# A change to a kernel

A Trainium2 kernel in raw Bass. Each change is traced through the code before it is run; then its result is given, and at the end why.

## The inputs

From the reference program:

~~~python
D_MODEL = 1024
BATCH = 1
SEQ = 256
DEPTH = 2
N_MIXERS = 4
N_META = 16
Q_BLOCK = 128
EPS = 1e-6
POOL_WINDOWS = (2, 4, 8, 16)
N_POOL_GROUPS = len(POOL_WINDOWS)
POOL_GROUP = D_MODEL // N_POOL_GROUPS
N_HEADS = 16
HEAD_DIM = D_MODEL // N_HEADS
MLA_HEADS = 16
MLA_Q_RANK = 384
MLA_KV_RANK = 256
MLA_NOPE = 64
MLA_ROPE = 32
MLA_V = 64
ROPE_THETA = 10000.0
D_FF = ((-(-8 * D_MODEL // 3) + 255) // 256) * 256
DEPTH_2 = 1
GRID_W = 64
CTX_LEN = 256
HEAD_DIM_2 = 64
NA_HEADS = 8
NA_WIDTH = NA_HEADS * HEAD_DIM_2
NA_WIN_H = 8
NA_WIN_W = 16
HY_WIDTH = D_MODEL // 2
HY_ORDER = 2
HY_SHORT = 3
HY_EMB = 33
HY_BANDS = (HY_EMB - 1) // 2
HY_FFN = 64
HY_FAST_DECAY = 0.3
HY_SLOW_DECAY = 1.5
HY_TARGET = 1e-2
HY_FILTER_SCALE = 0.008
HY_PROJ = (HY_ORDER + 1) * HY_WIDTH
FFN_HIDDEN = -(-(8 * D_MODEL) // (3 * 256)) * 256
N_MOD = 6
RMS_EPS = 1e-6
NEG_INF = -1e30
IN_WIDTH = 3 * NA_WIDTH + HY_PROJ + 2 * D_MODEL
_drawn_inputs = setup_inputs
def setup_inputs(seed=0):
    out = dict(first_inputs(seed))
    for name, value in second_inputs(seed + 1).items():
        if name != "x":
            out[name + "_2"] = value
    return out
def setup_inputs(seed=0):
    import zlib
    import numpy as np
    out = dict(_drawn_inputs(seed))
    spreads = {}
    factors = {'norm_mix': 2.685,
     'norm_ffn': 3.273,
     'pool_scale': 3.194,
     'final_norm': 2.719,
     'norm1_g_2': 8.0,
     'norm2_g_2': 31.6,
     'na_rpb_2': 64.0,
     'hy_conv_b_2': 8.0,
     'hy_sin_freq_2': 8.0,
     'final_g_2': 7.871}
    for name, (base, spread) in spreads.items():
        noise = np.random.default_rng([zlib.crc32(name.encode()), seed]).standard_normal(out[name].shape)
        drawn = base * np.exp(spread * noise) if base else spread * noise
        out[name] = __import__('jax').numpy.asarray(drawn.astype(out[name].dtype))
    for name, factor in factors.items():
        out[name] = (out[name] * factor).astype(out[name].dtype)
    return out
~~~

## The kernel

This version passes the check below. Parts that the changes do not touch are left out, as marked.

~~~python
import math
from contextlib import ExitStack
import numpy as np
from concourse import mybir
from concourse.alu_op_type import AluOpType as ALU
F32 = mybir.dt.float32
F32R = mybir.dt.float32r
ACT = mybir.ActivationFunctionType
D = 1024
KT = 8
T0 = 272
T1 = 256
NMETA = 16
NF = 22
EPS = 1e-6
# ... lines 16 to 18 left out
         ("final_norm", 8), ("norm1_g", 8), ("norm2_g", 8), ("final_g", 8), ("b_ada", 48),
         ("conv_w", 36), ("conv_b", 12), ("hy_b1", 1), ("hy_b2", 1), ("hy_freq", 1))
VCOL, NVEC = {}, 0
# ... lines 22 to 29 stand in the diff
PI_LO = float(np.float32(2 * math.pi - 6.28125 - float(np.float32(2 * math.pi - 6.28125))))
ROUND = 1.5 * 2.0 ** 23
def constants():
# ... lines 33 to 49 stand in the diff
    t = np.arange(T1)
    inv = f32(10000.0) ** (-np.arange(16, dtype=f32) / f32(16))
    pos = np.where((d // 32 == 0)[:, None], t[None, :] // 64, t[None, :] % 64).astype(f32)
    ang = pos * inv[d % 16][:, None]
    sign = np.where(d % 32 < 16, -1.0, 1.0)[:, None]
    o = {"rope": np.concatenate([np.cos(ang), np.sin(ang) * sign], axis=1).astype(f32)}
# ... lines 56 to 61 left out
    o["hy_z"] = np.ascontiguousarray(np.concatenate([lin, np.cos(bands * w), np.sin(-bands * w)], axis=1).T.astype(f32))
# ... lines 63 to 75 left out
    return np.ascontiguousarray(np.concatenate([x.transpose(0, 2, 1, 3) for x in halves], axis=1).reshape(8, 128, 384))
# ... lines 77 to 88 left out
NRAW, NSPLIT, LENT, SLOT = 6, 8, 5, 1024
# ... lines 90 to 128 left out
    slot, before, had = [], [], {}
# ... lines 130 to 139 left out
def build(nc, T):
    ctx = ExitStack()
    ctx.enter_context(nc.allow_low_precision(reason="float32r halves of exactly split float32 operands"))
    WORDS = 52800
    psum = ctx.enter_context(nc.psum_tensor("psum", [128, 8, 512], F32))
    spans, mem, memr = [], [], []
    def place(tensors, off, n, p0, p1):
        k = max(i for i, s in enumerate(spans) if s <= off)
        assert off + n <= (spans + [WORDS])[k + 1]
        return tensors[k][p0:p1, off - spans[k]:off - spans[k] + n]
    def f(off, n, p0=0, p1=128):
        return place(mem, off, n, p0, p1)
    def r(off, n, p0=0, p1=128):
        return place(memr, off, n, p0, p1)
    def rf(off, n, p0=0, p1=128):
        return r(off, n, p0, p1).bitcast(F32)
# ... lines 156 to 158 left out
        def take(self, n):
            o = self.at
            self.at += n
            assert self.at <= self.limit, (self.at, self.limit)
            return o
    top = Area(0, WORDS)
# ... lines 165 to 171 stand in the diff
    SQT = [top.take(T0), top.take(T0)]
    HID2 = top.take(512)
    GC, GA2, FN2, G2N = (top.take(8) for _ in range(4))
    SCR = top.at
    spans += [RAW, HI, H, SCR]
    for tensors, name, dtype in ((memr, "memr", F32R), (mem, "mem", F32)):
        with ExitStack() as held:
            for k, s0 in enumerate(spans):
                tensors.append(held.enter_context(
                    nc.sbuf_tensor(f"{name}{k}", [128, (spans + [WORDS])[k + 1] - s0], dtype)))
            if tensors is mem:
                ctx.push(held.pop_all())
# ... lines 184 to 193 stand in the diff
    FFN_LIMIT = SILC
    FN = (T0, T1, T1)
    FN0 = (0, NMETA, NMETA)
# ... lines 197 to 200 left out
    FTMP = [[[fa[i].take(FN[i]) for _ in range(4)] for _ in range(2)] for i in range(3)]
    FCOL = [fa[2].take(2) for _ in range(2)]
    sb = Area(SCR, FFN_LIMIT)
    QH, QL = [sb.take(256) for _ in range(2)], [sb.take(256) for _ in range(2)]
    KH, KL = [sb.take(T0) for _ in range(2)], [sb.take(T0) for _ in range(2)]
    TQ, TK, TV = sb.take(256), sb.take(T0), [sb.take(T0) for _ in range(2)]
    VH, VL, VM = ([sb.take(256) for _ in range(2)], [sb.take(256) for _ in range(2)], [sb.take(128) for _ in range(2)])
    Z1 = 192
    ZN = Z1 + T0
    BETA, KEEP, LATER, ATT = ([sb.take(ZN + 1) for _ in range(2)] for _ in range(4))
# ... lines 211 to 213 left out
    CTX, RC, CU = ex.take(8 * T1), ex.take(T1), [ex.take(T1) for _ in range(2)]
    SQA2, SQT2 = ex.take(T1), [ex.take(T1) for _ in range(2)]
# ... lines 216 to 227 left out
    VCH, VCL, VXH, VXL = (z5.take(2 * 512) for _ in range(4))
    PX = [z5.take(512) for _ in range(4)]
    TMP = [z5.take(T1) for _ in range(4)] + [RSTD]
# ... lines 231 to 243 left out
    YB, YHYH, YHYL = PM, W3R, W3R + 1024
    GATE = [TMP[m] if m < 4 else (PTH, PTL)[(m - 4) // 8] + T1 * ((m - 4) % 8) for m in range(16)]
    MH, ML = A2H, A2L
# ... lines 247 to 253 stand in the diff
        return f(H + i * T0 + n0, n)
    def a_hi(i, n0=0, n=T0):
# ... lines 256 to 263 stand in the diff
        return r(o, 256).rearrange("p (h q) -> p h q", h=2)
    def both(view, o, width, col):
        return view(o, 2 * width).rearrange("p (t c) -> p t c", t=2)[:, :, col:col + 128]
    def column(view, o):
        return view(o, KT * T0).rearrange("p (k t) -> p k t", k=KT)[:, :, T1:T1 + 1]
    def sem(name):
        return ctx.enter_context(nc.semaphore(name))
    def sems(names):
        return [sem(n) for n in names.split()]
    raw_in = [sem(f"raw_in{i}") for i in range(NRAW)]
    htok_in = [sem(f"htok_in{i}") for i in range(3)]
    nb_in = [sem(f"nb_in{i}") for i in range(2)]
    (cst_in, band_in, vec_in, h_in, c_in, ctx_in, fz_in, tables_in, w3_in, dft_in, decay_in,
     out_done) = sems("cst_in band_in vec_in h_in c_in ctx_in fz_in tables_in w3_in dft_in decay_in out_done")
    w_hi, w_lo, w_lo_pool, w_freed, kv_freed, ada_done, adac_done = sems(
        "w_hi w_lo w_lo_pool w_freed kv_freed ada_done adac_done")
    pre_dve, pre_act, pre_pool, x_hi, x_lo = sems("pre_dve pre_act pre_pool x_hi x_lo")
    band_mm, p_hi, p_lo, pool_mm, h_new = sems("band_mm p_hi p_lo pool_mm h_new")
    n_hi, n_lo, sq_prod, sq_done, sq_last, ms_mm, root_done, rstd_done = sems(
        "n_hi n_lo sq_prod sq_done sq_last ms_mm root_done rstd_done")
    gate_ev, up_ev, silu_done, prod_done, hid_hi, hid_lo, silc_done = sems(
        "gate_ev up_ev silu_done prod_done hid_hi hid_lo silc_done")
    q_ev, k_ev, v_ev, qk_hi, k_lo = sems("q_ev k_ev v_ev qk_hi k_lo")
    vt_mm, vt_hi, vt_lo, sc_mm, mask_done, sig_done, scan_done, att_done, sb_clear = sems(
        "vt_mm vt_hi vt_lo sc_mm mask_done sig_done scan_done att_done sb_clear")
    turn_mm, at_hi, at_lo, av_mm, o_hi, o_lo = sems("turn_mm at_hi at_lo av_mm o_hi o_lo")
    fil_mm, fil_dve, fil_act = sems("fil_mm fil_dve fil_act")
    c_u, c_hi, c_lo, sq2_prod, sq2_done = sems("c_u c_hi c_lo sq2_prod sq2_done")
    cx_mm, kc_hi, kc_lo, v_cp, vr_mm, vr_hi, vr_lo, fin_mm, fin_act, fin_dve = sems(
        "cx_mm kc_hi kc_lo v_cp vr_mm vr_hi vr_lo fin_mm fin_act fin_dve")
    mod_done, x2_u, x2_hi, x2_lo, k_cp, rope_dve, kx_hi, kx_lo, h_fin = sems(
        "mod_done x2_u x2_hi x2_lo k_cp rope_dve kx_hi kx_lo h_fin")
    q_cp, qn_hi, qn_lo, qr_hi, qr_lo, pad_zero, h_cp, conv_done, ht_mm, u_hi, u_lo, x1_cp = sems(
        "q_cp qn_hi qn_lo qr_hi qr_lo pad_zero h_cp conv_done ht_mm u_hi u_lo x1_cp")
    nb_zero, nb_done, ns_mm, ns_least, ns_exp, ns_norm, nt_mm, pt_hi, pt_lo, na_mm, yn_hi, yn_lo, gate_act = sems(
        "nb_zero nb_done ns_mm ns_least ns_exp ns_norm nt_mm pt_hi pt_lo na_mm yn_hi yn_lo gate_act")
    table_hi, table_lo, fl_mm, fl_dve, pm_hi, sp_mm, ks_done = sems(
        "table_hi table_lo fl_mm fl_dve pm_hi sp_mm ks_done")
    dt_mm, dt_dve, y_hi, back_mm, back_dve, back_hi = sems(
        "dt_mm dt_dve y_hi back_mm back_dve back_hi")
    ma_mm, mg_dve, mg_pool, m_hi, m_lo, sh_dve, sh_act, sh_lo = sems(
        "ma_mm mg_dve mg_pool m_hi m_lo sh_dve sh_act sh_lo")
    gain_act, end_mm, end_act, end_dve, end_out = sems("gain_act end_mm end_act end_dve end_out")
    tiles, entries = weight_tiles(T)
    slot, before = slots()
# ... lines 309 to 333 left out
    def tensor(pe):
# ... lines 335 to 351 left out
        def heads(out, qh, ql, kh, kl, n):
            for k, (a, b) in enumerate(((qh, kh), (qh, kl), (ql, kh))):
# ... lines 354 to 357 left out
        def tr(out, in_, p=128):
            return pe.transpose(out, in_, ident[0:p, 0:p])
# ... lines 360 to 362 left out
        def product(out, d, xh, xl, kts=range(KT), at=0):
            wh, wl = w_of(d)
            for kt in kts:
                last = mm3(out, r(wh + 128 * (kt - at), 128), r(wl + 128 * (kt - at), 128), xh(kt), xl(kt), kt == 0, kt == KT - 1)
# ... lines 367 to 382 stand in the diff
            for src, at, n in ((0, 16, 144), (2, 144, 128)):
                mm(pb(b, n, at=at), x(XH, src, 128), r(BH + 144 * g, n), False, False)
                last = mm(pb(b, n, at=at), x(XL, src, 128), r(BH + 144 * g, n), False, src == 2)
            last.then_inc(band_mm, 1)
        def pool_mix(g):
            wh, wl = weights(W_POOL + g)
            pe.wait_ge(p_lo, 2 * g + 2)
            for m in range(2):
                b = bank(("pm", 2 * g + m), h_new, 2 * g + m + 1)
                for k in range(2):
                    o = 256 * k + 128 * m
                    last = mm3(pb(b, T0), r(wh + o, 128), r(wl + o, 128), a_hi(2 * g + k), a_lo(2 * g + k), k == 0, k == 1)
                last.then_inc((pool_mm, w_freed)[m], 1)
        pe.wait_ge(pre_pool, 1)
# ... lines 397 to 414 stand in the diff
            d, n = W_FFN[i] + 2 * m, FNA[i]
            pairs = (("g", d, gate_ev), ("u", d + 1, up_ev))
# ... lines 417 to 547 left out
        for m in range(2, NF):
            gate_up(1, m)
            if m == 13:
# ... lines 551 to 554 left out
                mm(pb(b, T1), ones, f(SQT[1], T1), False, True).then_inc(ms_mm, 1)
            if m == 15:
                pe.wait_ge(fz_in, 48)
# ... lines 558 to 588 left out
        for i in range(KT):
            gemm(W_KV + i, ("cx", i), kc_lo if i < 4 else v_cp, i % 4 + 1, ctx_hi, ctx_lo, (c_lo, 1)).then_inc(cx_mm, 1)
            if i == 0:
# ... lines 592 to 595 left out
                mm(pb(b1, T1), ones, f(SQT[1], T1), False, True).then_inc(fin_mm, 1)
                pe.wait_ge(sq2_done, 8)
                mm(pb(b2, T1), ones, f(SQA2, T1), True, False)
                mm(pb(b2, T1), ones, f(SQT2[1], T1), False, True).then_inc(fin_mm, 1)
# ... lines 600 to 803 left out
    def vector(dve):
        place = [0]
        def low_halves(end):
            while place[0] <= entry_of[min(end, W_END) - 1]:
# ... lines 808 to 810 left out
                if kind == "tile":
                    if x >= POOL_LO:
                        n, (oh, ol) = tiles[x][1], w_of(x)
                        dve.wait_ge(w_hi, x + 1)
                        dve.tensor_tensor(r(ol, n), raw(e), rf(oh, n), ALU.subtract).then_inc(w_lo, 1)
                    continue
                dve.wait_ge(raw_in[e % NRAW], 16 * (e // NRAW + 1))
                dve.wait_ge(silc_done, 1)
                if x:
                    dve.wait_ge(ada_done, x)
                if x < 16:
                    dve.tensor_tensor_reduce(out=f(JUNK, 1024), in0=raw(e), in1=f(SILC + 1024, 1024), scale=1.0, scalar=0.0,
                                             op0=ALU.mult, op1=ALU.add, accum_out=f(MODC + x, 1)).then_inc(adac_done, 1)
                    dve.wait_ge(adac_done, x + 1)
                dve.tensor_tensor_reduce(out=f(JUNK, 1024), in0=raw(e), in1=f(SILC, 1024), scale=1.0, scalar=0.0,
# ... lines 826 to 831 stand in the diff
            n = ROWS[i][1]
            row = f(HTOK + D * i, D, 0, n)
# ... lines 834 to 850 stand in the diff
                                     ALU.mult, ALU.subtract).then_inc(p_lo, 1)
        def pool_add(g):
            for m in range(2):
                j = 2 * g + m
                dve.wait_ge(*((pool_mm, g + 1) if m == 0 else freed[W_POOL + g]))
                if j == 0:
                    dve.wait_ge(h_in, 16)
                dve.scalar_tensor_tensor(hx(j), pb(bank_of["pm", j], T0), vec("pool_scale", j), hx(j),
                                         ALU.mult, ALU.add).then_inc(h_new, 1)
        def norm_low(s, i, gain, n0, n):
            dve.wait_ge(n_hi, KT * s + i + 1)
            dve.scalar_tensor_tensor(a_lo(i, 0, n), hx(i, n0, n), gain, rf(AH + i * T0, n),
                                     ALU.mult, ALU.subtract).then_inc(n_lo, 1)
# ... lines 864 to 880 stand in the diff
            n, base, shift = FN[i], W_FFN[i], i == 2
            def finish(m):
                dve.wait_ge(hid_hi, NF * i + m + 1)
                minus(r(HL[i] + m * n, n), f(FTMP[i][m % 2][3], n), rf(HH[i] + m * n, n)).then_inc(hid_lo, 1)
# ... lines 885 to 957 left out
        def qk_low(p):
# ... lines 959 to 963 left out
            minus(r(KL[k], T0), f(TK, T0), rf(KH[k], T0)).then_inc(k_lo, 1)
        def v_low(p):
            k, b = p % 2, bank_of["vt", p]
            dve.wait_ge(vt_hi, 3 * p + 3)
            minus(r(VL[k], 256), pb(b, 256), rf(VH[k], 256)).then_inc(vt_lo, 1)
            minus(r(VM[k], 128, 64, 80), pb(b, 128, 0, 16, at=256), rf(VM[k], 128, 0, 16)).then_inc(vt_lo, 1)
        def sticks(p):
            dve.wait_ge(sc_mm, p + 1)
            for h in range(2):
                b = bank_of["s", p, h]
                for o, n in ((16, Z1 - 16), (Z1 + 144, 128)):
                    dve.tensor_tensor(pb(b, n, at=o), pb(b, n, at=o), f(CST + C_TRI, n), ALU.add).then_inc(mask_done, 1)
# ... lines 976 to 982 left out
        def turned_low(p):
            dve.wait_ge(at_hi, 4 * p + 1)
            minus(r(AL1, 512), pb(bank_of["t1", p]), rf(AH1, 512)).then_inc(at_lo, 1)
            dve.wait_ge(at_hi, 4 * p + 2)
            minus(r(AL2, 256), pb(bank_of["t2", p], 256), rf(AH2, 256)).then_inc(at_lo, 1)
            dve.wait_ge(at_hi, 4 * p + 4)
            minus(r(AM, 512, 32, 48), pb(bank_of["tm", p], 512, 0, 16), rf(AM, 512, 0, 16)).then_inc(at_lo, 1)
        def out_low(p):
            for h in range(2):
                p0, p1 = 64 * h, 64 * h + 64
                dve.wait_ge(o_hi, 2 * p + 2)
                minus(r(OL + 256 * p, 256, p0, p1), pb(bank_of["av", p], 256, p0, p1, at=256 * h),
                      rf(OH + 256 * p, 256, p0, p1)).then_inc(o_lo, 1)
# ... lines 996 to 1021 left out
        def filter_layer(n, bias):
# ... lines 1023 to 1029 left out
            dve.tensor_scalar(K, K, ROUND, None, ALU.subtract, ALU.bypass).then_inc(fil_dve, 1)
# ... lines 1031 to 1035 left out
        def beside(m):
# ... lines 1037 to 1049 left out
            if m == 18:
                filter_layer(1, "hy_b2")
                dve.memset(rf(HID2, 512), 0.0).then_inc(fil_dve, 1)
                dve.wait_ge(fil_act, 3)
                minus(r(HID2 + T1, T1, 0, 64), f(FH, T1, 0, 64), rf(HID2, T1, 0, 64)).then_inc(fil_dve, 1)
        def context(m):
            u = f(CU[m % 2], T1)
            if m == 0:
                dve.wait_ge(rstd_done, 4)
                dve.wait_ge(mod_done, 3)
                dve.wait_ge(ctx_in, 16)
# ... lines 1061 to 1064 left out
            dve.scalar_tensor_tensor(a_lo(m, 0, T1), u, f(MODC + m, 1), rf(AH + m * T0, T1),
                                     ALU.add, ALU.subtract).then_inc(c_lo, 1)
# ... lines 1067 to 1080 left out
        def v_rows_low(n):
            oh, ol = ((VCH, VCL), (VXH, VXL))[n // 4]
            dve.wait_ge(vr_hi, n + 1)
            minus(both(r, ol, 512, 128 * (n % 4)), pb(bank_of["vr", n], 256).rearrange("p (t c) -> p t c", t=2),
                  both(rf, oh, 512, 128 * (n % 4))).then_inc(vr_lo, 1)
# ... lines 1086 to 1243 left out
        minus(r(W3S, 2048, 64, 128), f(W3R, 2048, 0, 64), rf(W3S, 2048, 0, 64)).then_inc(table_lo, 1)
        na_low(3)
        def matrix_low(n):
            dve.wait_ge(table_hi, n + 2)
            minus(r(MATL, 1024), f(MATR, 1024), rf(MATH, 1024)).then_inc(table_lo, 1)
        def filter_tile(n):
            c = 13 * n
            for t in range(2):
                for d in range(2):
                    dve.wait_ge(fl_mm, 4 * n + 2 * t + d + 1)
                    if n == t == d == 0:
                        dve.wait_ge(decay_in, 32)
# ... lines 1256 to 1266 left out
                dve.tensor_tensor(hb, hf, hb, ALU.subtract).then_inc(fl_dve, 1)
                c += 2
                for i, x in enumerate((pl, hb)):
                    o = PM + 2048 * i + 512 * t
                    dve.wait_ge(pm_hi, 4 * n + 2 * t + i + 1)
                    minus(r(o + 1024, 512), x, rf(o, 512)).then_inc(fl_dve, 1)
                    c += 1
        def transform(n):
            for ft in range(2):
# ... lines 1276 to 1287 left out
                dve.tensor_tensor(t1, t1, t2, ALU.subtract).then_inc(dt_dve, 1)
                dve.wait_ge(dt_dve, c + 4)
                dve.tensor_tensor(t3, t3, t4, ALU.add).then_inc(dt_dve, 1)
                for i, x in enumerate((t1, t3)):
                    o = YB + 1024 * i + 512 * ft
                    dve.wait_ge(y_hi, 4 * n + 2 * ft + i + 1)
                    minus(r(o + 2048, 512), x, rf(o, 512)).then_inc(dt_dve, 1)
# ... lines 1295 to 1312 left out
        for t in range(2):
# ... lines 1314 to 1317 left out
            minus(r(UL + 512 * t, 512), z, rf(UH + 512 * t, 512)).then_inc(back_dve, 1)
# ... lines 1319 to 1322 left out
        for j in range(4):
# ... lines 1324 to 1327 left out
            minus(r(YHYL + T1 * j, T1), z, rf(YHYH + T1 * j, T1)).then_inc(back_dve, 1)
        used(32)
        def merged_low(i):
            dve.wait_ge(m_hi, i + 1)
            minus(r(ML + T1 * i, T1), f(MRG[i % 2][0], T1), rf(MH + T1 * i, T1)).then_inc(m_lo, 1)
# ... lines 1333 to 1345 left out
        for o in (AH, AL):
            dve.memset(rf(o, KT * T0).rearrange("p (k t) -> p k t", k=KT)[:, :, T1:T1 + 2], 0.0).then_inc(sh_dve, 1)
        dve.wait_ge(sh_act, 1)
        minus(column(r, AL), f(MOD + 24, 8).rearrange("p (k t) -> p k t", t=1), column(rf, AH)).then_inc(sh_lo, 1)
# ... lines 1350 to 1366 left out
        for q in range(2):
            dve.tensor_scalar(f(DIAG + 128 * q, 128), ident, f(TOK + q, 1), float(D), ALU.mult, ALU.mult).then_inc(end_dve, 1)
# ... lines 1369 to 1374 left out
    def scalar(act):
        place = [0]
        def high_halves(end):
            while place[0] < min(end, W_END):
                d = place[0]
                e, n, (oh, ol) = entry_of[d], tiles[d][1], w_of(d)
                place[0] += 1
                act.wait_ge(raw_in[e % NRAW], 16 * (e // NRAW + 1))
                if before[d] is not None:
                    act.wait_ge(*freed[before[d]])
                if W_FFN[2] <= d < W_FFN[2] + NSPLIT - LENT:
                    act.wait_ge(m_lo, KT)
                act.activation(r(oh, n), raw(e), ACT.Copy).then_inc(w_hi, 1)
        def copy(out, in_, scale=1.0):
            return act.activation(out, in_, ACT.Copy, bias=0.0, scale=scale)
        act.wait_ge(pre_dve, 1)
        act.activation(f(SS + 9, 1), f(SS + 10, 1), ACT.Sqrt)
        n = ROWS[2][1]
        act.wait_ge(htok_in[2], 16)
        act.activation(f(XL + 2 * D, D, 0, n), f(HTOK + 2 * D, D, 0, n), ACT.Square, bias=0.0, scale=D ** -0.5,
# ... lines 1395 to 1408 stand in the diff
        def norm_high(s, h, i, gain, n0, n):
            act.wait_ge(h_new, KT * h + i + 1)
            copy(a_hi(i, 0, n), hx(i, n0, n), gain).then_inc(n_hi, 1)
        def pool_norm(g):
# ... lines 1413 to 1429 stand in the diff
            for m in range(NF):
                k, c = m % 2, NF * i + m + 1
                TT, SSL, UU, GG = FTMP[i][k]
                if m == 0:
# ... lines 1434 to 1442 stand in the diff
                act.activation(f(SSL, n), f(TT, n), ACT.Silu, bias=f(FCOL[k], 1) if shift else 0.0).then_inc(silu_done, 1)
                if 0 < m < NF - 1:
                    high_halves(base + 2 * (m + 1) + 6)
                act.wait_ge(prod_done, c)
                copy(r(HH[i] + m * n, n), f(GG, n)).then_inc(hid_hi, 1)
                if hook:
                    hook(m)
            high_halves(base + 2 * NF + 6)
            for m in range(KT):
                d = base + 2 * NF + 3 * m
                high_halves(d + 7)
                after(m)
                if hook or m != KT - 2:
                    high_halves(d + 9)
        ffn(0, 1, lambda m: norm_high(1, 1, m, vec("norm_mix1", m), 0, T0))
        def qk_high(p):
            k = p % 2
            high_halves(W_SB + 3 * (p + 1) + 6)
# ... lines 1461 to 1463 left out
            copy(r(QH[k], 256), f(TQ, 256)).then_inc(qk_hi, 1)
            act.wait_ge(k_ev, p + 1)
            copy(r(KH[k], T0), f(TK, T0)).then_inc(qk_hi, 1)
        def v_high(p):
# ... lines 1468 to 1473 left out
            copy(r(VH[k], 256), pb(b, 256)).then_inc(vt_hi, 1)
            for p0 in (0, 32):
                copy(r(VM[k], 128, p0, p0 + 16), pb(b, 128, 0, 16, at=256)).then_inc(vt_hi, 1)
# ... lines 1477 to 1484 left out
        def turned_high(p):
# ... lines 1486 to 1488 left out
            copy(r(AH1, 512), pb(bank_of["t1", p])).then_inc(at_hi, 1)
            copy(r(AH2, 256), pb(bank_of["t2", p], 256)).then_inc(at_hi, 1)
            for p0 in (0, 64):
                copy(r(AM, 512, p0, p0 + 16), pb(bank_of["tm", p], 512, 0, 16)).then_inc(at_hi, 1)
        def out_high(p):
            act.wait_ge(av_mm, p + 1)
            for h in range(2):
                p0, p1 = 64 * h, 64 * h + 64
                copy(r(OH + 256 * p, 256, p0, p1), pb(bank_of["av", p], 256, p0, p1, at=256 * h)).then_inc(o_hi, 1)
        act.wait_ge(ms_mm, 2)
        act.activation(f(SROOT, T0), pb(bank_of["ms", 2], T0), ACT.Sqrt, bias=epsc).then_inc(root_done, 1)
# ... lines 1500 to 1519 left out
        def beside(m):
            if m == 13:
                act.wait_ge(ms_mm, 4)
                act.activation(f(RC, T1), pb(bank_of["ms", 4], T1), ACT.Sqrt, bias=epsc).then_inc(root_done, 1)
# ... lines 1524 to 1526 left out
            if m == 18:
# ... lines 1528 to 1531 left out
                copy(r(HID2, T1, 0, 64), f(FH, T1, 0, 64)).then_inc(fil_act, 1)
                copy(r(HID2, T1, 64, 128), f(FH, T1, 0, 64)).then_inc(fil_act, 1)
# ... lines 1534 to 1543 left out
        for i in range(KT):
            if i == 0:
                act.wait_ge(fin_mm, 1)
                act.activation(f(SROOT, T1), pb(bank_of["fin1"], T1), ACT.Sqrt, bias=epsc).then_inc(fin_act, 1)
# ... lines 1548 to 1552 left out
            if i < 4:
                copy(r(KCH + T1 * i, T1), pb(bank_of["cx", i], T1)).then_inc(kc_hi, 1)
            else:
                if i > 5:
                    act.wait_ge(vr_mm, i - 5)
                copy(f(TMP[i % 2], T1), pb(bank_of["cx", i], T1)).then_inc(v_cp, 1)
            act.wait_ge(x2_u, i + 1)
            act.activation(r(A2H + T1 * i, T1), f(TMP[2 + i % 2], T1), ACT.Identity, bias=f(MOD + i, 1)).then_inc(x2_hi, 1)
        def k_step(p):
# ... lines 1562 to 1567 left out
            copy(f(TMP[2], T1), pb(bank_of["k5", p], T1)).then_inc(k_cp, 1)
            act.wait_ge(rope_dve, 4 * p + 4)
            copy(r(KXH + T1 * p, T1), f(TMP[4], T1)).then_inc(kx_hi, 1)
        def q_step(p):
            act.wait_ge(vr_mm, (3, 8)[p]) if p < 2 else act.wait_ge(qr_lo, p)
            act.wait_ge(*freed[mix_w(f"q{p}")])
            copy(f(TMP[0], T1), pb(bank_of["q5", p], T1), 0.125).then_inc(q_cp, 1)
# ... lines 1575 to 1577 left out
            copy(r(QN[0], T1), f(TMP[0], T1)).then_inc(qn_hi, 1)
        def q_turned(p):
            act.wait_ge(rope_dve, 16 + 4 * p + 4)
            copy(r(QR[0], T1), f(TMP[4], T1)).then_inc(qr_hi, 1)
        def v_step(p):
# ... lines 1583 to 1588 left out
            copy(f(TMP[(p + 1) % 2], T1), pb(bank_of["v5", p], T1)).then_inc(v_cp, 1)
        def h_step(j):
# ... lines 1591 to 1598 left out
            copy(f(PADB[k] + 1, T1), pb(b, T1)).then_inc(h_cp, 1)
# ... lines 1600 to 1602 left out
        def h_rows(j):
            b = pb(bank_of["ht", j], 256).rearrange("p (t c) -> p t c", t=2)
            act.wait_ge(ht_mm, j + 1)
            if j < 4:
                copy(both(r, UH, 512, 128 * j), b).then_inc(u_hi, 1)
            else:
                copy(both(f, X1T, 512, 128 * (j - 4)), b).then_inc(x1_cp, 1)
# ... lines 1610 to 1618 left out
        def weights_high(p):
# ... lines 1620 to 1623 left out
            for kt in range(4):
                act.wait_ge(nt_mm, 4 * p + kt + 1)
                copy(r(PTH + 512 * kt, 512), pb(bank_of["nt", p, kt])).then_inc(pt_hi, 1)
        def na_high(p):
            act.wait_ge(na_mm, p + 1)
            for h in range(2):
                p0, p1 = 64 * h, 64 * h + 64
                copy(r(YNH + T1 * p, T1, p0, p1), pb(bank_of["na", p], T1, p0, p1, at=T1 * h)).then_inc(yn_hi, 1)
# ... lines 1632 to 1698 left out
        act.wait_ge(w3_in, 16)
        copy(r(W3S, 2048, 0, 64), f(W3R, 2048, 0, 64)).then_inc(table_hi, 1)
        na_high(3)
        def matrix_high(n):
            act.wait_ge(dft_in, 16 * (n + 1))
            if n:
                act.wait_ge(sp_mm, 8)
            copy(r(MATH, 1024), f(MATR, 1024)).then_inc(table_hi, 1)
        def filter_tile(n):
            for t in range(2):
                for i in range(2):
# ... lines 1710 to 1713 left out
                    copy(r(PM + 2048 * i + 512 * t, 512), f(src, 512)).then_inc(pm_hi, 1)
        def spectrum(n):
            if n == 0:
                act.wait_ge(table_lo, 1)
            for ft in range(2):
                for c in range(2):
                    act.wait_ge(sp_mm, 4 * n + 2 * ft + c + 1)
                    copy(f(KS[n] + 1024 * ft + 512 * c, 512), pb(bank_of["sp", n, ft, c]), 1.0 / 256).then_inc(ks_done, 1)
        def transform(n):
            for ft in range(2):
                base = (SPARE, [PX[0], PX[2]])[ft]
                for i in range(2):
# ... lines 1726 to 1728 left out
                    copy(r(YB + 1024 * i + 512 * ft, 512), f(base[i], 512)).then_inc(y_hi, 1)
# ... lines 1730 to 1758 left out
        for t in range(2):
            act.wait_ge(back_dve, 2 * t + 1)
            act.wait_ge(dt_mm, 4)
            copy(r(UH + 512 * t, 512), f(SPARE[t], 512)).then_inc(back_hi, 1)
# ... lines 1763 to 1768 left out
        for j in range(4):
            act.wait_ge(back_dve, 2 * j + 5)
            copy(r(YHYH + T1 * j, T1), f(SPARE[j % 2] + T1 * (j // 2), T1)).then_inc(back_hi, 1)
        gate(15)
        used(32)
        def merged_high(i):
            act.wait_ge(mg_pool, i + 1)
            copy(r(MH + T1 * i, T1), f(MRG[i % 2][0], T1)).then_inc(m_hi, 1)
# ... lines 1777 to 1782 left out
        copy(column(r, AH), f(MOD + 24, 8).rearrange("p (k t) -> p k t", t=1)).then_inc(sh_act, 1)
# ... lines 1784 to 1787 left out
        def after_last(m):
# ... lines 1789 to 1794 left out
            copy(f(HG + T1 * m, T1), hx(m, NMETA, T1), vec("final_g", m)).then_inc(gain_act, 1)
        ffn(2, 5, after_last)
        act.wait_ge(end_mm, 1)
        act.activation(f(TOK, 2), pb(bank_of["end1"], 2), ACT.Sqrt, bias=epsc).then_inc(end_act, 1)
    def gpsimd(pool):
# ... lines 1800 to 1815 left out
                pool.wait_ge(sq_prod, 6 * s + i)
                pool.wait_ge(sq_done, 7 * s + i)
                pool.tensor_tensor(f(SQA, n), f(SQA, n), f(SQT[k], n), ALU.add).then_inc(sq_done, 1)
# ... lines 1819 to 1827 stand in the diff
            pool.tensor_tensor(r(ol, n), raw(entry_of[d]), rf(oh, n), ALU.subtract).then_inc(w_lo_pool, 1)
        squares(0, None, (h_new, 1, True), hx, T0)
        squares(1, (ms_mm, 1), (h_new, KT + 1, True), hx, T0)
        for o in VM:
            pool.memset(rf(o, 128), 0.0).then_inc(sb_clear, 1)
        pool.memset(rf(AM, 512), 0.0).then_inc(sb_clear, 1)
        for o in KEEP:
            pool.memset(f(o + ZN, 1), 1.0).then_inc(sb_clear, 1)
        for p in range(8):
            for h in range(2):
# ... lines 1838 to 1840 left out
                for x, (c, n) in enumerate(((0, 144), (Z1, T0))):
# ... lines 1842 to 1844 left out
        squares(3, (ms_mm, 3), (ctx_in, 16, False), lambda i: f(CTX + T1 * i, T1), T1)
# ... lines 1846 to 1876 left out
        for h in range(8):
            if h == 0:
                pool.wait_ge(tables_in, 32)
# ... lines 1880 to 1887 left out
    def sync(sp):
        place = [0]
        def raws(end):
            while place[0] <= entry_of[min(end, W_END) - 1]:
                e = place[0]
                kind, x = entries[e]
                place[0] += 1
                if e >= NRAW:
                    sp.wait_ge(*taken[e - NRAW])
# ... lines 1897 to 1910 stand in the diff
        sp.dma_start(f(CTX, 8 * T1), T["ctx"]).then_inc(ctx_in, 16)
        sp.dma_start(f(FZ, T1, 0, 33), T["hy_z"]).then_inc(fz_in, 16)
        sp.dma_start(f(FW1, 64, 0, 33), T["hy_w1"]).then_inc(fz_in, 16)
        sp.dma_start(f(FW2, 64, 0, 64), T["hy_w2"]).then_inc(fz_in, 16)
        raws(W_MIX + 4)
        sp.wait_ge(h_new, 4 * KT)
        sp.wait_ge(c_lo, KT)
        sp.dma_start(f(ROPE, 2 * T1), T["rope"]).then_inc(tables_in, 16)
        sp.dma_start(f(NMASK, 384), T["na_mask"]).then_inc(tables_in, 16)
        sp.wait_ge(nb_zero, 2)
        bias(0)
        bias(1)
        for p, end in enumerate((14, 19, 20)):
            raws(W_MIX + end)
            sp.wait_ge(ns_least, 4 * p + 4)
            bias(2 * p + 2)
            bias(2 * p + 3)
        raws(W_MIX + 23)
        sp.wait_ge(ns_mm, 8)
        sp.wait_ge(ns_least, 16)
        sp.dma_start(f(W3R, 2048, 0, 64), T["hy_w3"]).then_inc(w3_in, 16)
        sp.dma_start(f(MATR, 1024), T["dft_k"]).then_inc(dft_in, 16)
        raws(W_MIX + 24)
        sp.wait_ge(nt_mm, 16)
        sp.dma_start(f(DEC, 1024), T["decay"]).then_inc(decay_in, 16)
        sp.wait_ge(na_mm, 4)
        sp.dma_start(f(ROW, 1024, 0, 1), T["hy_bias"]).then_inc(decay_in, 16)
        sp.wait_ge(table_lo, 2)
        sp.dma_start(f(MATR, 1024), T["dft_s"]).then_inc(dft_in, 16)
        raws(W_END)
        for k, (i, n) in enumerate(OUTS):
            sp.wait_ge(end_out, k + 1)
            sp.dma_start(T["out"][:, T1 * i:T1 * (i + n)], f(HG + T1 * i, n * T1)).then_inc(out_done, 16)
        sp.wait_ge(out_done, 16 * len(OUTS))
# ... lines 1945 to 1950 left out
def layout(inp):
# ... lines 1952 to 1957 left out
        return v.reshape(-1, 128).T
    def pad(v):
# ... lines 1960 to 1966 stand in the diff
         "norm1_g": cols(g["norm1_g_2"][0]), "norm2_g": cols(g["norm2_g_2"][0]), "final_g": cols(g["final_g_2"]),
         "b_ada": cols(g["b_ada_2"][0]), "conv_w": cols(g["hy_conv_w_2"][0]), "conv_b": cols(g["hy_conv_b_2"][0]),
         "hy_b1": pad(g["hy_ffn_b1_2"][0]), "hy_b2": pad(g["hy_ffn_b2_2"][0]), "hy_freq": pad(g["hy_sin_freq_2"][0])}
    o["vecs"] = A(np.concatenate([v[n] for n, _ in _VECS], axis=1))
    o["c2"] = A(np.concatenate([g["c_2"][0], g["c_ctx_2"]]))
# ... lines 1972 to 1977 left out
    o["w_mix_o"] = A(np.concatenate([tiles(g["w_na_o_2"][0]), tiles(g["w_hy_o_2"][0])], axis=2))
# ... lines 1979 to 1990 left out
    T = {k: nc.dram_tensor("in_" + k, a.shape, F32, kind="ExternalInput").ap() for k, a in arrays.items()}
# ... lines 1992 to 1995 left out
~~~

## The check

Each version is built for the chip and then run in the instruction-level simulator with its race detector on. The run must end, and the outputs must be finite and agree with the reference within bounds. A version can fail by a data race, a semaphore race, a deadlock, NaN or inf, wrong values, a read of memory that it has not written, or a refusal by the build. The simulator fills memory that was never written with NaN and refuses most reads of bytes that still belong to an earlier tile.

## Change 1, to the kernel above

~~~diff
--- before.py
+++ after.py
@@ -22,8 +22,8 @@
 for _n, _c in _VECS:
     VCOL[_n] = NVEC
     NVEC += _c
-C_ID, C_ONE, C_EPS, C_TRI, C_POOL = 0, 128, 256, 257, 433
-NCONST = C_POOL + 4 * 144
+C_ID, C_ONE, C_TRI, NCONST = 0, 128, 256, 432
+NBAND = 4 * 144
 ROWS = ((16, 128), (0, 16), (144, 128))
 SWAP = [(i + 16) % 32 for i in range(32)]
 PI_HI, PI_MID = 6.28125, float(np.float32(2 * math.pi - 6.28125))
@@ -33,17 +33,18 @@
     c = np.zeros((128, NCONST), np.float32)
     c[:, C_ID:C_ID + 128] = np.eye(128)
     c[:, C_ONE:C_ONE + 128] = 1.0 / D
-    c[:, C_EPS] = EPS
     q, k = np.arange(128)[:, None], np.arange(176)[None, :]
     c[:, C_TRI:C_TRI + 176] = np.where(k < q, 0.0, NEG)
-    first = np.zeros((16, 4 * T0), np.float32)
+    band, first = np.zeros((128, NBAND), np.float32), np.zeros((16, 4 * T0), np.float32)
     for g, w in enumerate(WINDOWS):
         s, t = np.arange(128)[:, None], np.arange(144)[None, :]
-        c[:, C_POOL + 144 * g:C_POOL + 144 * (g + 1)] = ((t >= s) & (t < s + w)) / w - (t == s)
+        band[:, 144 * g:144 * (g + 1)] = ((t >= s) & (t < s + w)) / w - (t == s)
         s, t = np.arange(16)[:, None], np.arange(T0)[None, :]
         count = np.minimum(t + 1, w).astype(np.float32)
         first[:, T0 * g:T0 * (g + 1)] = np.where((t >= s) & (t < s + w), np.float32(1) / count, np.float32(0)) - (t == s)
-    return c, first
+    high = (first.view(np.uint32) & np.uint32(0xFFFFF000)).view(np.float32)
+    rest = np.concatenate([(first - high)[:, T0 * g:T0 * g + 16] for g in range(4)], axis=1)
+    return c, band, high, rest
 def tables():
     f32 = np.float32
     d = np.arange(128) % 64
@@ -165,7 +166,7 @@
     RAW, HI, LO = top.take(NRAW * SLOT), top.take(NSPLIT * SLOT), top.take(NSPLIT * SLOT)
     H = top.take(KT * T0)
     AH, AL = top.take(KT * T0), top.take(KT * T0)
-    CST = top.take(C_POOL)
+    CST, EPSC = top.take(NCONST), top.take(1)
     VEC = top.take(NVEC)
     MOD, MODC = top.take(48), top.take(16)
     RSTD, SROOT, SQA = top.take(T0), top.take(T0), top.take(T0)
@@ -184,10 +185,10 @@
     st = Area(SCR, WORDS)
     HTOK = st.take(3 * D)
     XH, XL = st.take(3 * D), st.take(3 * D)
-    NBAND = 4 * 144 + 4 * T0
-    BAND, BH, BL = st.take(NBAND), st.take(NBAND), st.take(4 * 16)
+    BH, BL = st.take(NBAND + 4 * T0), st.take(4 * 16)
+    XCOLS = ((0, 256), (256, 256), (512, 512))
     SS = st.take(11)
-    WARM, NWARM = st.take(512), 8
+    WARM, NWARM = st.take(512), 7
     sil = Area(WORDS - 3 * 1024, WORDS)
     SILC, JUNK = sil.take(2048), sil.take(1024)
     assert st.at <= SILC
@@ -247,7 +248,7 @@
     MRG = [[SPARE[0] + T1 * (2 + k), SPARE[1] + T1 * (2 + k)] for k in range(2)]
     TOK, DIAG = SROOT, RSTD
     OUTS = ((0, 2), (2, 2), (4, 2), (6, 1), (7, 1))
-    ident, ones, epsc = f(CST + C_ID, 128), f(CST + C_ONE, 128), f(CST + C_EPS, 1)
+    ident, ones, epsc = f(CST + C_ID, 128), f(CST + C_ONE, 128), f(EPSC, 1)
     def vec(name, i=0, p1=128):
         return f(VEC + VCOL[name] + i, 1, 0, p1)
     def hx(i, n0=0, n=T0):
@@ -256,8 +257,6 @@
         return r(AH + i * T0 + n0, n)
     def a_lo(i, n0=0, n=T0):
         return r(AL + i * T0 + n0, n)
-    def firsts(m, o, w):
-        return m(o, 4 * w, 0, 16).rearrange("p (g w) -> p g w", g=4)[:, :, 0:16]
     def pb(b, n=512, p0=0, p1=128, at=0):
         return psum[p0:p1, b, at:at + n]
     def two(o):
@@ -367,16 +366,18 @@
             return last
         def mean_square(root, s, n):
             b = bank(("ms", root), root_done, root)
+            pe.wait_ge(cst_in, 16)
             pe.wait_ge(sq_done, 7 * (s + 1))
             mm(pb(b, n), ones, f(SQA, n), True, False)
             pe.wait_ge(sq_last, s + 1)
             mm(pb(b, n), ones, f(SQT[1], n), False, True).then_inc(ms_mm, 1)
         def pooled(i):
             g = i // 2
+            pe.wait_ge(x_lo, (3, 6, 9, 9)[g])
             b = bank(("p", i), p_lo, i + 1)
             def x(half, src, n):
                 return r(half + D * src + 128 * i, 128, 0, n)
-            fb = r(BH + 4 * 144 + T0 * g, T0, 0, 16)
+            fb = r(BH + NBAND + T0 * g, T0, 0, 16)
             mm(pb(b, T0), x(XH, 1, 16), fb, True, False)
             mm(pb(b, T0), x(XL, 1, 16), fb, False, False)
             mm(pb(b, 16), x(XH, 1, 16), r(BL + 16 * g, 16, 0, 16), False, False)
@@ -397,18 +398,15 @@
         at[0] = 1
         for k in range(NWARM):
             mm(pb(0), f(WARM, 128), f(WARM, 512), True, True)
-        pe.wait_ge(pre_dve, 6)
-        pe.wait_ge(pre_pool, 2)
-        pe.wait_ge(x_lo, 3)
+        pe.wait_ge(band_in, 48)
         for i in range(4):
             pooled(i)
-        pe.wait_ge(x_lo, 6)
+        pool_mix(0)
         pooled(4)
         pooled(5)
-        pool_mix(0)
+        pool_mix(1)
         pooled(6)
         pooled(7)
-        pool_mix(1)
         pool_mix(2)
         pool_mix(3)
         def gate_up(i, m, s=None):
@@ -826,6 +824,7 @@
                                          op0=ALU.mult, op1=ALU.add, accum_out=f(MOD + x, 1)).then_inc(ada_done, 1)
         def minus(out, x, hi):
             return dve.tensor_tensor(out, x, hi, ALU.subtract)
+        dve.memset(f(EPSC, 1), EPS)
         dve.memset(f(SS, 11), 1.0).then_inc(pre_dve, 1)
         dve.wait_ge(pre_dve, 1)
         for i in range(2):
@@ -834,17 +833,14 @@
             dve.wait_ge(htok_in[i], 16)
             dve.tensor_tensor_reduce(out=f(XL + D * i, D, 0, n), in0=row, in1=row, scale=1.0 / D, scalar=0.0,
                                      op0=ALU.mult, op1=ALU.add, accum_out=f(SS + i, 1, 0, n)).then_inc(pre_dve, 1)
-        dve.wait_ge(band_in, 32)
-        dve.tensor_copy(r(BH, 4 * 144), f(BAND, 4 * 144)).then_inc(pre_dve, 1)
         dve.wait_ge(pre_act, 2)
         dve.reciprocal(f(SS + 6, 3), f(SS + 3, 3)).then_inc(pre_dve, 1)
-        dve.tensor_copy(r(BH + 4 * 144, 4 * T0, 0, 16), f(BAND + 4 * 144, 4 * T0, 0, 16)).then_inc(pre_dve, 1)
-        for half in range(2):
-            for i, (_, n) in enumerate(ROWS):
-                o = D * i + 512 * half
-                dve.wait_ge(x_hi, 3 * half + i + 1)
-                dve.scalar_tensor_tensor(r(XL + o, 512, 0, n), f(HTOK + o, 512, 0, n), f(SS + 6 + i, 1, 0, n),
-                                         rf(XH + o, 512, 0, n), ALU.mult, ALU.subtract).then_inc(x_lo, 1)
+        def scaled_low(c):
+            for i in range(3):
+                o, w, n = D * i + XCOLS[c][0], XCOLS[c][1], ROWS[i][1]
+                dve.wait_ge(x_hi, 3 * c + i + 1)
+                dve.scalar_tensor_tensor(r(XL + o, w, 0, n), f(HTOK + o, w, 0, n), f(SS + 6 + i, 1, 0, n),
+                                         rf(XH + o, w, 0, n), ALU.mult, ALU.subtract).then_inc(x_lo, 1)
         def pooled_low(i):
             dve.wait_ge(p_hi, i + 1)
             dve.scalar_tensor_tensor(a_lo(i), pb(bank_of["p", i], T0), vec("norm_mix0", i), rf(AH + i * T0, T0),
@@ -864,17 +860,24 @@
         def pool_norm(g):
             for j in (2 * g, 2 * g + 1):
                 norm_low(0, j, vec("norm_ffn0", j), 0, T0)
-        for i in range(6):
-            pooled_low(i)
+        scaled_low(0)
+        scaled_low(1)
+        pooled_low(0)
+        pooled_low(1)
+        scaled_low(2)
+        pooled_low(2)
+        pooled_low(3)
         pool_add(0)
+        pooled_low(4)
+        pooled_low(5)
+        pool_norm(0)
+        pool_add(1)
         pooled_low(6)
         pooled_low(7)
-        pool_add(1)
-        pool_norm(0)
+        pool_norm(1)
         pool_add(2)
-        pool_norm(1)
+        pool_norm(2)
         pool_add(3)
-        pool_norm(2)
         pool_norm(3)
         low_halves(W_FFN[0] + 6)
         def ffn(i, root, after, hook=None):
@@ -1395,14 +1398,12 @@
                        accum_out=f(SS + 2, 1, 0, n)).then_inc(pre_act, 1)
         act.wait_ge(pre_dve, 3)
         act.wait_ge(pre_act, 1)
-        act.wait_ge(cst_in, 16)
         act.activation(f(SS + 3, 3), f(SS, 3), ACT.Sqrt, bias=epsc).then_inc(pre_act, 1)
-        act.wait_ge(pre_dve, 5)
-        for half in range(2):
-            for i, (_, n) in enumerate(ROWS):
-                o = D * i + 512 * half
-                copy(r(XH + o, 512, 0, n), f(HTOK + o, 512, 0, n), f(SS + 6 + i, 1, 0, n)).then_inc(x_hi, 1)
-            high_halves(2 * half + 2)
+        act.wait_ge(pre_dve, 4)
+        def scaled_high(c):
+            for i in range(3):
+                o, w, n = D * i + XCOLS[c][0], XCOLS[c][1], ROWS[i][1]
+                copy(r(XH + o, w, 0, n), f(HTOK + o, w, 0, n), f(SS + 6 + i, 1, 0, n)).then_inc(x_hi, 1)
         def pooled_high(i):
             act.wait_ge(band_mm, i + 1)
             copy(a_hi(i), pb(bank_of["p", i], T0), vec("norm_mix0", i)).then_inc(p_hi, 1)
@@ -1413,17 +1414,27 @@
             act.wait_ge(*freed[W_POOL + g])
             for j in (2 * g, 2 * g + 1):
                 norm_high(0, 0, j, vec("norm_ffn0", j), 0, T0)
+        scaled_high(0)
+        high_halves(1)
+        scaled_high(1)
         act.wait_ge(vec_in, 16)
-        for i in range(4):
-            pooled_high(i)
-        high_halves(6)
+        pooled_high(0)
+        pooled_high(1)
+        high_halves(2)
+        scaled_high(2)
+        pooled_high(2)
+        pooled_high(3)
+        high_halves(4)
         pooled_high(4)
         pooled_high(5)
         pool_norm(0)
+        high_halves(5)
         pooled_high(6)
         pooled_high(7)
-        for g in range(1, 4):
-            pool_norm(g)
+        pool_norm(1)
+        high_halves(6)
+        pool_norm(2)
+        pool_norm(3)
         high_halves(W_FFN[0] + 6)
         def ffn(i, root, after, hook=None):
             n, base, shift = FN[i], W_FFN[i], i == 2
@@ -1434,9 +1445,9 @@
                     high_halves(base + 10)
                     act.wait_ge(ms_mm, root)
                     act.activation(f(SROOT, n), pb(bank_of["ms", root], n), ACT.Sqrt, bias=epsc).then_inc(root_done, 1)
-                    if i == 0:
-                        act.wait_ge(c_in, 16)
-                        act.activation(f(SILC, 2048), f(SILC, 2048), ACT.Silu).then_inc(silc_done, 1)
+                if i == 0 and m == 2:
+                    act.wait_ge(c_in, 16)
+                    act.activation(f(SILC, 2048), f(SILC, 2048), ACT.Silu).then_inc(silc_done, 1)
                 act.wait_ge(gate_ev, c)
                 if m >= 2:
                     act.wait_ge(prod_done, c - 2)
@@ -1819,9 +1830,6 @@
         def tokens(i):
             return hx(i, NMETA, T1)
         pool.memset(f(WARM, 512), 0.0).then_inc(pre_pool, 1)
-        pool.wait_ge(pre_dve, 6)
-        pool.tensor_tensor(firsts(r, BL, 16), firsts(f, BAND + 4 * 144, T0), firsts(rf, BH + 4 * 144, T0),
-                           ALU.subtract).then_inc(pre_pool, 1)
         for d in range(POOL_LO):
             n, (oh, ol) = tiles[d][1], w_of(d)
             pool.wait_ge(w_hi, d + 1)
@@ -1897,14 +1905,19 @@
                 sp.dma_start(raw(e), tiles[x][0] if kind == "tile" else T["w_ada"][x]).then_inc(raw_in[e % NRAW], 16)
         def bias(h):
             sp.dma_start(f(NB[h % 2], 384), T["bias"][h]).then_inc(nb_in[h % 2], 16)
-        for i, (lo, n) in enumerate(ROWS):
+        for i in (0, 2, 1):
+            lo, n = ROWS[i]
             sp.dma_start(f(HTOK + D * i, D, 0, n), T["htok"][lo:lo + n]).then_inc(htok_in[i], 16)
-        sp.dma_start(f(CST, C_POOL), T["cst"][:, 0:C_POOL]).then_inc(cst_in, 16)
-        sp.dma_start(f(BAND, 4 * 144), T["cst"][:, C_POOL:]).then_inc(band_in, 16)
-        sp.dma_start(f(BAND + 4 * 144, 4 * T0, 0, 16), T["pool_first"]).then_inc(band_in, 16)
+        sp.dma_start(f(BH + NBAND, 4 * T0, 0, 16), T["pool_first"]).then_inc(band_in, 16)
+        sp.dma_start(f(BL, 4 * 16, 0, 16), T["pool_rest"]).then_inc(band_in, 16)
+        sp.dma_start(f(BH, NBAND), T["band"]).then_inc(band_in, 16)
+        raws(1)
         sp.dma_start(f(VEC, NVEC), T["vecs"]).then_inc(vec_in, 16)
-        raws(NRAW)
+        raws(4)
         sp.dma_start(f(H, KT * T0), T["ht"]).then_inc(h_in, 16)
+        raws(6)
+        sp.dma_start(f(CST, NCONST), T["cst"]).then_inc(cst_in, 16)
+        raws(9)
         sp.dma_start(f(SILC, 2048), T["c2"].partition_broadcast(128)).then_inc(c_in, 16)
         raws(W_FFN[1] + 16)
         sp.wait_ge(*freed[W_SBO + 7])
@@ -1960,7 +1973,7 @@
         return np.concatenate([v, np.zeros(128 - v.size, np.float32)])[:, None]
     h = np.concatenate([g["meta"], g["x"][0]], axis=0)
     o = {"htok": A(h), "ht": A(h.T.reshape(8, 128, T0).transpose(1, 0, 2).reshape(128, 8 * T0))}
-    o["cst"], o["pool_first"] = constants()
+    o["cst"], o["band"], o["pool_first"], o["pool_rest"] = constants()
     v = {"norm_mix0": cols(g["norm_mix"][0]), "norm_mix1": cols(g["norm_mix"][1]),
          "norm_ffn0": cols(g["norm_ffn"][0]), "norm_ffn1": cols(g["norm_ffn"][1]),
          "pool_scale": cols(g["pool_scale"][0]), "final_norm": cols(g["final_norm"]),
~~~

### Trace

1. The hunks in order.
- Constants: `C_EPS` and `C_POOL` go, `C_TRI` becomes 256, `NCONST` 432, `NBAND` 576.
- `constants()`: returns `band`, a host-truncated `high` and `rest` of shape [16, 64].
- Layout: `CST` is 432 words and `EPSC` one word. `BAND` goes, `BH` is 576 + 1088 words, `XCOLS` is new, `NWARM` is 7.
- `epsc` points at `EPSC`; `firsts` is deleted.
- PE: `mean_square` waits `cst_in`; `pooled` waits `x_lo` (3, 6, 9, 9); `band_in` 48 replaces three waits; `pool_mix` calls move.
- DVE: memset of `EPSC`; two copies into `BH` go; `scaled_low` is new; new order.
- ACT: the `cst_in` wait goes; `pre_dve` 5 becomes 4; `scaled_high` is new; new order; the Silu on `SILC` moves to m == 2.
- Pool: the subtraction into `BL` goes.
- SP: DMAs straight into `f(BH...)` and `f(BL...)`; new order.
- Host: new arrays `band`, `pool_rest`.

2. Space. The top area keeps its size: 433 words before, 432 + 1 now. `st` shrinks by the 1664 words of `BAND`. Both asserts stay true.

3. Is `epsc` written before ACT reads it? `dve.memset(f(EPSC, 1), EPS)` carries no increment. The next instruction, `dve.memset(f(SS, 11), 1.0).then_inc(pre_dve, 1)`, writes other bytes. The first reader is the Sqrt with `bias=epsc`, after `act.wait_ge(pre_dve, 3)`. The Trainium skill, page "PSUM — Partial Sum Buffer", gives the VectorE queue as strict FIFO and says engine-attached updates fire on completion. Count 3 comes from the third datapath instruction after the memset, with `dve.wait_ge(pre_dve, 1)` between. The memset stands ahead of that chain on the same queue, so the wait covers it. Later Sqrt uses follow on ACT.

4. `pre_dve` counts. Memset gives 1, the two reduces 2 and 3, the reciprocal 4. `act.wait_ge(pre_dve, 4)` therefore means `SS + 6..8` is written. DVE reads `SS + 6 + i` in `scaled_low` only after `x_hi`, which ACT raises after that wait. Both waits for 6 are deleted, as is the wait for `pre_pool` 2.

5. `x_hi` and `x_lo`. `scaled_high(c)` raises `x_hi` to 3c+1..3c+3, and `scaled_low(c)` waits exactly those. `pooled(i)` reads columns 128i..128i+127 of all three row blocks. For i = 0, 1 that is columns 0–255, c = 0, count 3. For i = 2, 3 it is 256–511, count 6. For i = 4..7 it is 512–1023, count 9. The `XL` regions used as junk by the reduces and the Square are finished, since `x_hi` follows `pre_dve` 4, which follows `pre_act` 2. `htok_in[0..1]` reaches ACT through `pre_dve` 3. All reads are covered.

6. Does the new order close a cycle? Run by hand:
- ACT `scaled_high(0)`, `high_halves(1)`, `scaled_high(1)` bring `x_hi` to 6; DVE brings `x_lo` to 6; PE issues `pooled(0..3)`.
- ACT `pooled_high(0, 1)`, `high_halves(2)`, `scaled_high(2)`; DVE `pooled_low(0, 1)`, `scaled_low(2)`: `p_lo` 2, `x_lo` 9.
- PE `pool_mix(0)` needs `p_lo` 2 and weight 0, both available; then `pooled(4, 5)`.
- `pool_mix(1)` needs `p_lo` 4 and tile 1 from `high_halves(2)`. DVE `pool_add(0)` brings `h_new` to 2; ACT `pool_norm(0)` then passes.
- `pool_mix(2)` needs `p_lo` 6 and tile 2 from `high_halves(4)`; `pool_mix(3)` needs `p_lo` 8, which DVE gives after `pool_add(1)`, whose `pool_mix(1)` is already issued.

Allocation order is p0–p3, pm0, pm1, p4, p5, pm2, pm3, p6, p7, pm4–pm7. Under reuse eight allocations back, pm2 waits `p_lo` 1, pm4 waits `h_new` 1 and pm7 waits `p_lo` 6, all reachable. The body of `bank` is left out. `norm_high` overwrites `a_hi(2g)` only after `freed[W_POOL + g]`. No cycle appears.

7. SP order. `raws(9)` reaches entries 6 to 8, which wait `taken[0..2]`, released once early weight tiles are split. Those splits need `high_halves` only, none of which waits `c_in`. `ht` and `cst` are issued before `raws(9)`, so the waits of `pool_add(0)` for `h_in` and of `mean_square` for `cst_in` are not held by it. `c2` follows; ACT waits `c_in` at m == 2. Would DVE block on `silc_done` earlier? That depends on where the ada entries lie in `entries`, and those lines are left out.

8. `CST` readers. `ones` is first read in `mean_square`, now behind `pe.wait_ge(cst_in, 16)`. `ident` and `C_TRI` are read in attention and at the end, downstream of PE instructions after that wait. `C_TRI + 176` = 432 stays inside `CST`.

9. `band_in`. Three DMAs add 16 each and PE waits 48, the full sum, so all have landed. Shapes match: [16, 1088], [16, 64], [128, 576].

10. Values. The band holds 1/w, 1/w − 1, or 0 with w a power of two, which fits the short mantissa. `high` keeps 11 mantissa bits. `rest` can hold up to 12 significant bits, one leading plus eleven. For t ≥ 16, `count` equals w, so dropping those columns of `rest` loses nothing. The arithmetic is equivalent.

11. Who writes `BH` and `BL` under the name PE reads? `r` indexes `memr`, `f` indexes `mem`. The setup loop allocates `memr0..3` first and lets its `ExitStack` close, freeing them; it then allocates `mem0..3` over the same space and keeps only those with `ctx.push(held.pop_all())`. They are two tensors with different names and dtypes over the same bytes.

In the passing version the writers of these operands were `dve.tensor_copy(r(BH, ...), f(BAND, ...))` and `pool.tensor_tensor(firsts(r, BL, 16), ...)`, compute instructions with a float32r output on `memr3`. Every printed float32r operand follows that form: `r(oh, n)`, `r(XH + o, ...)`, `r(QH[k], 256)`; even zero fills go through `rf`, which is `memr`.

After the change the only writers are `sp.dma_start(f(BH + NBAND, ...))`, `f(BL, ...)` and `f(BH, NBAND)`, all on `mem3` as float32. PE still reads `fb = r(BH + NBAND + T0 * g, T0, 0, 16)`, `r(BL + 16 * g, ...)` and `r(BH + 144 * g, n)` on `memr3`. No instruction writes those ranges of `memr3` any more before `pooled` reads them. The staging through `BAND` existed because of the Trainium skill, page "DMA: Bandwidth & Descriptors": a float32r destination always casts, and casting is for GpSimd's queue only.

The first matmul of `pooled(0)`, `mm(pb(b, T0), x(XH, 1, 16), fb, True, False)`, thus reads bytes last written under `mem3`, through the name `memr3`. The simulator refuses most reads of bytes that belong to another tensor. On whether the build also checks the producer of a float32r operand, the Trainium skill does not say.

12. Weighing. Semaphore counts, orders and values hold in steps 3 to 10; the unsignalled `EPSC` memset is the weakest of them and rests on `pre_dve` 3. The finding of step 11 does not depend on schedule: it occurs at the first real matmul after `pe.wait_ge(band_in, 48)`. A build refusal over an unrounded float32r operand would come earlier but is not shown by the printed lines. A pass would need ownership kept by address alone. The forecast is a refused read of `BH` through `memr3` in `pooled(0)`.

Verdict before the run: it reads memory that it has not written, or goes out of bounds (chance of passing: 30 in 100).

### Result

The version read memory that it had not written, or went out of bounds.

~~~text
RuntimeError: Attempt to read data for sbuf tensor memr3 (id: 9) accessed memory that's potentially conflicting with
  - mem3 (line 181, 
~~~

## Trying a fix

Step 11 found this fault: `memr3` is the name behind `r(BH ...)` and `r(BL ...)`, `mem3` the one the three DMAs wrote. The message is cut after `line 181`, in the allocation loop. The repair needs float32 writes under `memr3`, which `rf` gives without a cast.

~~~diff
--- before.py
+++ after.py
@@ -1909,7 +1909,7 @@
             lo, n = ROWS[i]
             sp.dma_start(f(HTOK + D * i, D, 0, n), T["htok"][lo:lo + n]).then_inc(htok_in[i], 16)
-        sp.dma_start(f(BH + NBAND, 4 * T0, 0, 16), T["pool_first"]).then_inc(band_in, 16)
-        sp.dma_start(f(BL, 4 * 16, 0, 16), T["pool_rest"]).then_inc(band_in, 16)
-        sp.dma_start(f(BH, NBAND), T["band"]).then_inc(band_in, 16)
+        sp.dma_start(rf(BH + NBAND, 4 * T0, 0, 16), T["pool_first"]).then_inc(band_in, 16)
+        sp.dma_start(rf(BL, 4 * 16, 0, 16), T["pool_rest"]).then_inc(band_in, 16)
+        sp.dma_start(rf(BH, NBAND), T["band"]).then_inc(band_in, 16)
         raws(1)
         sp.dma_start(f(VEC, NVEC), T["vecs"]).then_inc(vec_in, 16)
~~~

Writer and reader of all three ranges now share `memr3`, and both sides of each DMA are float32, so no cast arises. Addresses, sizes and the count of 48 stay. The risks are a build rule on who may produce a float32r operand, the `EPSC` memset without an increment, and an order in left-out lines of `bank` or `entries`. The existing `memset(rf(...))` fills speak for the first being allowed. Chance of passing: 77 in 100.

The patched version was refused by the build.

~~~text
DOES NOT COMPILE: [INTERNAL_ERROR] [NCC_INLA001] Unhandled exception with message: === BIR verification failed ===
Reason: Instruction output is consumed by FP32r matmult I-62 but is not rounded to FP32r
Instruction: I-14375
Opcode: DMACopy
Instruction Source: (DMACopy: I-14375)Source Kernel "kernel:"File "kernel.py",line 1911
Output index: 0
Argument AP:
Access Pattern: [[21172,16],[1,1088]]
Offset: 9792
Memory Location: {memr3}@SB<0,143040>(128x84688)#Internal DebugInfo: <memr3||[128, 21172]>
[cut]
~~~

### A second try, on top of the first

The first fault is no longer reported, but the patch fell short. The build refuses a DMACopy whose output the matmul I-62 reads. Its address arithmetic is exact: `HTOK`, `XH`, `XL` take 9 × 1024 = 9216 words, plus `NBAND` 576 gives offset 9792, and [1,1088] over 16 partitions is `pool_first`. The access goes through `rf`, so the output dtype is float32, and the float32r matmul I-62 needs this producer, the DMACopy, to round to float32r. The `pool_rest` and `band` DMAs have the same slip. A float32r destination on SP would be a cast, which belongs to the GpSimd queue. The repair supplies a compute write with an `r` output: stage through `mem3` and copy on DVE after the reciprocal, as the passing version did, keeping the host split. `BL` follows `BH`, so one copy serves both 16-partition arrays.

~~~diff
--- before.py
+++ after.py
@@ -186,5 +186,5 @@
     HTOK = st.take(3 * D)
     XH, XL = st.take(3 * D), st.take(3 * D)
-    BH, BL = st.take(NBAND + 4 * T0), st.take(4 * 16)
+    BAND, BH, BL = st.take(NBAND + 4 * T0 + 4 * 16), st.take(NBAND + 4 * T0), st.take(4 * 16)
     XCOLS = ((0, 256), (256, 256), (512, 512))
     SS = st.take(11)
@@ -399,5 +399,5 @@
         for k in range(NWARM):
             mm(pb(0), f(WARM, 128), f(WARM, 512), True, True)
-        pe.wait_ge(band_in, 48)
+        pe.wait_ge(pre_dve, 6)
         for i in range(4):
             pooled(i)
@@ -836,4 +836,7 @@
         dve.wait_ge(pre_act, 2)
         dve.reciprocal(f(SS + 6, 3), f(SS + 3, 3)).then_inc(pre_dve, 1)
+        dve.wait_ge(band_in, 48)
+        dve.tensor_copy(r(BH, NBAND), f(BAND, NBAND)).then_inc(pre_dve, 1)
+        dve.tensor_copy(r(BH + NBAND, 4 * T0 + 4 * 16, 0, 16), f(BAND + NBAND, 4 * T0 + 4 * 16, 0, 16)).then_inc(pre_dve, 1)
         def scaled_low(c):
             for i in range(3):
@@ -1909,7 +1912,7 @@
             lo, n = ROWS[i]
             sp.dma_start(f(HTOK + D * i, D, 0, n), T["htok"][lo:lo + n]).then_inc(htok_in[i], 16)
-        sp.dma_start(rf(BH + NBAND, 4 * T0, 0, 16), T["pool_first"]).then_inc(band_in, 16)
-        sp.dma_start(rf(BL, 4 * 16, 0, 16), T["pool_rest"]).then_inc(band_in, 16)
-        sp.dma_start(rf(BH, NBAND), T["band"]).then_inc(band_in, 16)
+        sp.dma_start(f(BAND + NBAND, 4 * T0, 0, 16), T["pool_first"]).then_inc(band_in, 16)
+        sp.dma_start(f(BAND + NBAND + 4 * T0, 4 * 16, 0, 16), T["pool_rest"]).then_inc(band_in, 16)
+        sp.dma_start(f(BAND, NBAND), T["band"]).then_inc(band_in, 16)
         raws(1)
         sp.dma_start(f(VEC, NVEC), T["vecs"]).then_inc(vec_in, 16)
~~~

All three operands now come from DVE copies with float32r outputs. `pre_dve` reads 4 after the reciprocal, as ACT expects, and 6 after the copies, as PE expects. The area ends at 9216 + 1728 + 1728 + 11 + 512 = 13195 words, below 21172 − 3072 = 18100. SP issues the band DMAs before any wait, so DVE cannot block on them. Left over are the `EPSC` memset without an increment and a cycle through left-out `bank` or `entries`. Chance of passing: 80 in 100.

The patched version passed the check.

The patched version passed the check, which confirms producer and tensor name together, not each hunk alone; it was not run on a chip. The patch cures the fault. It gives up the direct landing of the constants, and `scaled_low` now stands behind `band_in` 48, which it does not need. GpSimd, after its `WARM` memset, was another place for the copies.

The second try's "after the reciprocal, as the passing version did" holds only of the `4 * T0` copy: the `4 * 144` copy stood before it, and GpSimd wrote `BL`. "The first fault is no longer reported" shows little, since the build refused that patch. The first try argued from the `memset(rf(...))` fills to a DMA through `rf`; the refusal of the DMACopy shows that the one does not carry over to the other.

## Why change 1 failed

Two rules decide the case. From the simulator: most reads of bytes last written under one tensor name are refused under another that aliases them. From the build, in the second run: a write that brings a kernel input straight in under the tensor name that a float32r matmul reads must round to float32r, and a DMA through `rf` does not. The zero memsets through `rf` get past the build in the passing kernel, so the rule is not shown to reach them. The failing version got past the build, where the DMAs wrote another tensor. Before the change, the DVE copies and the GpSimd subtraction met both rules.

In the failing version `band_in` 48 already ordered the data; whether a chip reads DMA-written float32 correctly as float32r was not run.

The trace in hindsight. Step 11 decided it. One phrase there, "Every printed float32r operand follows that form", is too wide: the form named is a float32r output, and the zero fills through `rf` have a float32 one. They share the tensor `memr`. The reduces and the Square also write junk through `f(XL + D * i, D, 0, n)` and its like; `scaled_low` rewrites those bytes through `r` before PE reads them. The motive given for `BAND` was a guess; the second run shows a further need, the rounding. Step 7 is wrong that the splits "need `high_halves` only": the low halves, such as `pool.tensor_tensor(r(ol, n), raw(entry_of[d]), rf(oh, n), ALU.subtract)`, read the raw slots as well; the failure did not turn on this.

The first result settles that the build let the failing version through and that the simulator goes by tensor name. It does not settle that the build ignores the producer of a float32r operand: the second run shows that it checks one once the write carries the reader's tensor name. The patched version keeps the unsignalled `EPSC` memset of step 3, so the simulator accepts it. Step 6 rested on the left-out body of `bank`, step 7 on the left-out `entries`, step 8 on left-out readers of `ident`.

To carry over. Where two tensors alias the same SBUF bytes and a change removes a staging copy, check for each read that the last writer of those bytes used the same tensor name as the reader, and for a float32r matmul operand that a writer which brings in data rounds to float32r; the zero memsets through `rf` are accepted here. A full semaphore wait orders the data but supplies neither.
